# A change to a kernel

A Trainium2 kernel in raw Bass. Each change is traced through the code before it is run; then its result is given, and at the end why.

## The inputs

From the reference program:

~~~python
D_MODEL = 1024
BATCH = 1
SEQ = 256
DEPTH = 1
A_HEADS = 8
A_HEAD_DIM = 64
A_WIDTH = A_HEADS * A_HEAD_DIM
IDX_HEADS = 4
IDX_DIM = 64
TOPK_MAX = 256
B_HEADS = 8
B_NOPE_DIM = 64
B_ROPE_DIM = 32
B_QK_DIM = B_NOPE_DIM + B_ROPE_DIM
B_V_DIM = 64
B_WIDTH = B_HEADS * B_V_DIM
Q_LORA = 256
KV_LORA = 128
ROPE_THETA = 10000.0
REL_BUCKETS = 32
REL_MAX_DIST = 128
N_BRANCHES = 2
D_FF = 4 * D_MODEL
Q_BLOCK = 128
EPS = 1e-6
NEG_INF = -1e30
IN_SIZES = (A_WIDTH, A_HEAD_DIM, A_HEAD_DIM, IDX_HEADS * IDX_DIM, IDX_DIM, IDX_HEADS,
            Q_LORA, KV_LORA, B_ROPE_DIM, N_BRANCHES * D_MODEL)
D_IN = sum(IN_SIZES)
DEPTH_2 = 2
N_MIXERS = 2
N_HEADS = 16
HEAD_DIM = 64
ATTN_WIDTH = N_HEADS * HEAD_DIM
A_KV_HEADS = 2
A_WINDOW = 128
B_KV_HEADS = 2
CMP_BLOCK = 32
CMP_STRIDE = 16
CMP_HIDDEN = 256
SEL_BLOCK = 64
SEL_TOPK = 16
SEL_LOCAL = 2
B_WINDOW = 512
REL_MAX_DIST_2 = 1024
D_FF_2 = -(-(8 * D_MODEL) // (3 * 256)) * 256
BLOCK_Q = 128
SEL_QCHUNK = 64
RMS_EPS = 1e-6
def setup_inputs(seed=0):
    out = dict(first_inputs(seed))
    for name, value in second_inputs(seed + 1).items():
        if name != "x":
            out[name + "_2"] = value
    return out
def setup_inputs(seed=0):
    import zlib
    import numpy as np
    out = dict(_drawn_inputs(seed))
    spreads = {}
    factors = {'b_gate': 8.0,
     'q_latent_norm_g': 8.0,
     'kv_latent_norm_g': 8.0,
     'mlp_norm_g': 3.018,
     'attn_norm_2': 3.616,
     'a_b_qkv_2': 4.778,
     'a_sinks_2': 4.181,
     'b_cmp_pos_2': 4.162}
    for name, (base, spread) in spreads.items():
        noise = np.random.default_rng([zlib.crc32(name.encode()), seed]).standard_normal(out[name].shape)
        drawn = base * np.exp(spread * noise) if base else spread * noise
        out[name] = jnp.asarray(drawn.astype(out[name].dtype))
    for name, factor in factors.items():
        out[name] = (out[name] * factor).astype(out[name].dtype)
    return out
~~~

## The kernel

This version passes the check below. Parts that the changes do not touch are left out, as marked.

~~~python
import math
from contextlib import ExitStack
import numpy as np
import concourse.bass as bass
from concourse import mybir
from concourse.alu_op_type import AluOpType as ALU
F32 = mybir.dt.float32
F32R = mybir.dt.float32r
BF16 = mybir.dt.bfloat16
I32 = mybir.dt.int32
ACT = mybir.ActivationFunctionType
AX = mybir.AxisListType
P = 128
T = 256
NT = T // P
D = 1024
KC = D // P
HD = 64
# ... lines 19 to 22 left out
NB = 32
PERIOD = 3 * P
REPS = P + 1
NC = (T - 32) // 16 + 1
HID = 256
FF1 = 4096
FF2 = 2816
EPS = 1e-6
# ... lines 31 to 38 left out
COL = {}
_at = 0
for _n, _k in VECS:
    COL[_n] = _at
    _at += _k
NVEC = _at
# ... lines 45 to 54 left out
def shape_constants():
# ... lines 56 to 66 left out
    def onehot(dist, masked):
        oh = np.zeros((NB + 1, dist.size), np.float32)
        b = np.searchsorted(t2, np.maximum(dist, 0), side="right") - 1
        oh[b, np.arange(dist.size)] = 1.0
        oh[NB] = masked
# ... lines 72 to 81 left out
def weight_slots():
    slots, tiles, stage = [], [], {}
# ... lines 84 to 88 left out
        stage[name] = (len(slots), len(tiles))
    def plain(w, layer, kc0, kc, c0, cols, cuts=None):
# ... lines 91 to 131 left out
    for layer in range(2):
# ... lines 133 to 153 left out
SLOTS, TILES, STAGE = weight_slots()
def area(work, at, *shape):
    n = int(np.prod(shape))
    ap = work[:, at:at + n]
    names = "abcd"[:len(shape)]
    if len(shape) == 1:
        return ap
    return ap.rearrange(f"p ({' '.join(names)}) -> p {' '.join(names)}",
                        **{k: v for k, v in zip(names[1:], shape[1:])})
def build_program(nc, A, out):
    ctx = ExitStack()
    with ctx:
        def sb(name, shape, dt=F32, where=ctx):
            return where.enter_context(nc.sbuf_tensor(name, shape, dt))
        def sem(name):
            return ctx.enter_context(nc.semaphore(name))
# ... lines 170 to 176 left out
        hh = sb("hh", [P, KC, T], F32R)
        hl = sb("hl", [P, KC, T], F32R)
        ident = sb("ident_sb", [P, P])
        ones = sb("ones", [P, P])
        cols = sb("cols", [P, NVEC + 32])
# ... lines 182 to 184 left out
        var = sb("var", [P, T])
        rstd = sb("rstd", [P, T])
        rtmp = sb("rtmp", [P, T])
# ... lines 188 to 204 left out
        ang = sb("ang", [P, 3, NT, MR // 2])
        tab4 = sb("tab4", [P, 2, 8])
        rhs4 = sb("rhs4", [P, 4, 8])
        rhs4p = [sb(f"rhs4_part{i}", [P, 4, 8], BF16) for i in range(3)]
# ... lines 209 to 214 stand in the diff
        W = 22912
        s1 = ExitStack()
        work = sb("work", [P, W], where=s1)
        s1.close()
        s2 = ExitStack()
        sb("_before_y", [P, 18304], where=s2)
        yh = sb("yh", [P, KC, T], F32R, where=s2)
        yl = sb("yl", [P, KC, T], F32R, where=s2)
        s2.close()
        s7 = ExitStack()
# ... lines 225 to 230 stand in the diff
        cl = sb("cl", [P, 3, T], F32R, where=s5)
        s5.close()
        s3 = ExitStack()
        hidh = sb("hidh", [P, FF1 // P, T], F32R, where=s3)
        hidl = sb("hidl", [P, FF1 // P, T], F32R, where=s3)
# ... lines 236 to 243 left out
        qs = sb("qs", [P, 16, T], F32R, where=s6)
        kh = sb("kh", [P, 2, 2, T], F32R, where=s6)
        kl = sb("kl", [P, 2, 2, T], F32R, where=s6)
        s6.close()
        ctx.enter_context(nc.sbuf_tensor("_work_place", [P, W], F32))
# ... lines 249 to 254 stand in the diff
        aq = area(work, 7168, 4, T)
        ak = area(work, 8192, T)
        av = area(work, 8448, NT, HD)
        mq = area(work, 8576, MH, T)
        mk = area(work, 10624, MH, T)
# ... lines 260 to 267 left out
        relu_d = [area(work, 17792, 4, P), area(work, 16768, 4, T)]
        y_tok = area(work, 17792, HU, HD)
        vT = area(work, 20352, 4, T)
        craw = area(work, 21376, 2, HID)
        score = [area(work, 22400, T), area(work, 21376, T)]
# ... lines 273 to 278 stand in the diff
        y_tmp = area(work, 12672, HU, HD)
        c_hid = area(work, 13184, 2, 2, 2 * NC)
        c_v = area(work, 13334, 2, HD)
        gate48 = area(work, 13462, NT, 48)
        c_tmp = area(work, 21888, 3, 4 * 2 * NC)
# ... lines 284 to 286 left out
        psum = [ctx.enter_context(nc.psum_tensor(f"bank{i}", [P, 512], F32)) for i in range(8)]
        tables = nc.dram_tensor("bias_tables", [2, 16, REPS, PERIOD], F32, kind="Internal").ap()
        x_loaded = sem("x_loaded")
        consts = sem("consts_loaded")
# ... lines 291 to 296 left out
        lo_done = sem("tile_lo_done")
        tiles_done = sem("tiles_done")
        full = [sem(f"bank_full{i}") for i in range(8)]
# ... lines 300 to 311 stand in the diff
        hh_done = sem("h_hi_done")
        h_done = sem("h_pair_done")
        table_out = sem("table_in_sbuf")
# ... lines 315 to 317 left out
        ev_dve = sem("evacuated_by_dve")
# ... lines 319 to 347 left out
        e_done = sem("ffn_first_done")
        neg_row = sem("mask_row_written")
        v_done = sem("ffn_value_done")
        v_hi = sem("ffn_value_hi_done")
        v_free = sem("ffn_pair_done")
        glu_seq = sem("glu_order")
# ... lines 354 to 362 left out
        norm_done_c = sem("latents_normalised")
# ... lines 364 to 366 left out
        N_VEC, N_CONST, N_LATE = 12, 9, 7
        block = ctx.enter_context(nc.Block())
        def tile_view(ring, n):
            _, kc, _, _, width = TILES[n]
            return ring[n % HL][:, 0:kc * width].rearrange("p (k n) -> p k n", k=kc)
        def raw_view(n):
            s, kc, pitch, c0, width = TILES[n]
# ... lines 374 to 379 left out
        UNITS = []
        for t in range(NT):
            UNITS.append(dict(name="mla", t=t, nk=P * (t + 1), scale=MQ ** -0.5, y=4,
# ... lines 383 to 385 left out
                              bias=lambda h, t=t: causal[t][:, :].unsqueeze(1).broadcast_to([P, 2, P * (t + 1)])))
        for t in range(NT):
            UNITS.append(dict(name="dsa", t=t, nk=P * (t + 1), scale=HD ** -0.5, y=0,
# ... lines 389 to 391 left out
                              bias=lambda h, t=t: bias1[t][:, h:h + 3:2, :]))
        for g in range(2):
            for t in range(NT):
                UNITS.append(dict(name="swa", t=t, nk=P * (t + 1), scale=HD ** -0.5, y=4 * g, sink=g,
# ... lines 396 to 398 left out
                                  bias=lambda h, t=t, g=g: bias2[:, 8 * g + h:8 * g + h + 3:2, P * (1 - t):T]))
        for g in range(2):
            for t in range(NT):
                for w in range(2):
                    u = dict(name=("slc", "win")[w], t=t, nk=P * (t + 1), scale=HD ** -0.5, branch=1 + w, g=g,
# ... lines 404 to 406 left out
                             bias=lambda h, t=t, g=g: bias2[:, 8 * g + h:8 * g + h + 3:2, P * (1 - t):T])
                    u["first"] = w == 0
                    UNITS.append(u)
                UNITS.append(dict(name="cmp", t=t, nk=NC, scale=HD ** -0.5, branch=0, g=g, first=False, y=4 * g,
# ... lines 411 to 413 left out
                                  bias=lambda h, t=t, g=g: biasC[:, t, :, 8 * g + h:8 * g + h + 3:2]
# ... lines 415 to 423 left out
        def s_out(u, k):
            if UNITS[u]["name"] == "cmp":
                return s_full(u, k)[:, :, NC * UNITS[u]["g"]:NC * UNITS[u]["g"] + NC]
            return s_full(u, k)
        def t_out(u, k):
            C, rows = (UNITS[u]["nk"] + P - 1) // P, min(P, UNITS[u]["nk"])
            return psum[T_BANK + k % 2][0:rows, 0:2 * C * P].rearrange("p (j c q) -> p j c q", j=2, c=C)
# ... lines 431 to 437 stand in the diff
        NORM = {}
        for i, n in enumerate(["attn", "mlp", "mid", "attn2_0", "ffn2_0", "attn2_1", "ffn2_1", "final"]):
            NORM[n] = i
        PAIR = {n: i for i, n in enumerate(n for n in NORM if n != "mid")}
        SUM_OF = {"mlp": "out", "mid": "ff2", "ffn2_0": "wo0", "attn2_1": "down0", "ffn2_1": "wo1", "final": "down1"}
        SUMMED = list(SUM_OF)
        SQ_AT, _n = {}, 0
# ... lines 445 to 456 stand in the diff
            return 2 + i % 2
        def x_ready(pe_or, name, fc):
            pe_or.wait_ge(x_done, 8 * RES[name] + fc + 1)
        fills = [0] * 8
        filled = {}
        @block.tensor
        def _(pe):
# ... lines 464 to 474 left out
                pe.matmul(o, ah, bl, start=False, stop=False)
                return pe.matmul(o, al, bh, start=False, stop=stop)
            def feature_tile(n, o, xh, xl, kc0=0, start=True, stop=True, norm=None, ready=None):
# ... lines 478 to 485 stand in the diff
                             start and k == 0, stop and k == kc - 1)
                return mm
            def token_tile(n, outs, xh, xl, c0, width, kc0=0):
# ... lines 489 to 502 left out
            def tile_ready(n, more=0):
                pe.wait_ge(lo_done, n + 1 + more)
            def half(b, j=0):
                return psum[b][:, T * j:T * j + T]
# ... lines 507 to 545 left out
            feature_tile(n, half(0), hh, hl, norm="attn").then_inc(tiles_done, 1)
            for j in range(2):
                tile_ready(n + 1 + j)
                open_bank(5 + j, ev[f"iq{j}"])
                feature_tile(n + 1 + j, half(5 + j), hh, hl).then_inc(tiles_done, 1)
                if j == 0:
                    to_rows("av", 0, 64, 64, 1, ev["ak"])
                    pe.wait_ge(consts, 16 * N_CONST)
                    pe.wait_ge(neg_row, 1)
                    for w in range(2):
                        b = (1, 3)[w]
# ... lines 557 to 568 stand in the diff
            feature_tile(n + 3, half(7)[0:TILES[n + 3][4], :], hh, hl).then_inc(tiles_done, 1)
            for j in range(2):
                tile_ready(n + 4 + j)
                open_bank(j, ev[f"cq{j}"])
                feature_tile(n + 4 + j, half(j), hh, hl).then_inc(tiles_done, 1)
# ... lines 574 to 583 left out
            def step_sums(c):
                for t in range(NT):
                    rows, width = (64, 16) if t == 0 else (P, 32)
# ... lines 587 to 640 left out
            for b in range(8):
                src, name = (q_full, "qT") if b < 4 else (k_full, "kT")
# ... lines 643 to 685 left out
            def rows_to_columns(u):
# ... lines 687 to 691 left out
                src = y_acc if "branch" in UNITS[u] else y_tok
# ... lines 693 to 718 left out
            for fc in range(KC):
# ... lines 720 to 728 left out
                mm.then_inc(tiles_done, 1)
            def square_projection(name, xh, xl, ready):
                for fc in range(KC):
# ... lines 732 to 734 left out
                    feature_tile(m, half(fc % 2), xh, xl, ready=ready if fc == 0 else None).then_inc(tiles_done, 1)
# ... lines 736 to 742 left out
            def up_tiles(i, n0, more, name, count=8):
                for j in range(count):
                    tile_ready(n0 + j, more)
# ... lines 746 to 754 stand in the diff
                for j in range(8):
                    tile_ready(n0 + j, more)
                    if j % 2 == 0:
                        pe.wait_ge(v_free, 2 + CHUNK0["ff1"] + 8 * (j // 2) + 8)
                    if j < 2:
                        pe.wait_ge(e_done, 2 + CHUNK0["ff1"] + FF1 // P - 1 + j)
                        pe.wait_ge(x_done, 8 * RES["ff2"] + 2 * i + j - 1)
                    feature_tile(n0 + j, half(j % 2), hidh, hidl, 8 * (j // 2), j < 2, j >= 6).then_inc(tiles_done, 1)
            def down_tiles(i, n0, more, name):
                for j in range(4):
                    tile_ready(n0 + j, more)
# ... lines 766 to 774 stand in the diff
            main_variance("mlp")
            for b in range(2):
                pe.wait_ge(*released[b])
            stage_loop("ff1", lambda i, n0, more: up_tiles(i, n0, more, "ff1"))
# ... lines 779 to 782 left out
            for layer in range(2):
# ... lines 784 to 786 left out
                for j in range(8):
                    tile_ready(n + j)
                    open_bank(j % 2, ev[f"{tag}q{j}"])
                    feature_tile(n + j, half(j % 2), hh, hl, norm=f"attn2_{layer}" if j == 0 else None)\
                        .then_inc(tiles_done, 1)
# ... lines 792 to 802 left out
                else:
# ... lines 804 to 815 left out
                    for kv in range(2):
                        for j in range(4):
# ... lines 818 to 822 left out
                            for k in range(4):
                                jp = 4 * j + k
                                at = slice(2 * NC * jp, 2 * NC * (jp + 1))
# ... lines 826 to 830 left out
                    for kv in range(2):
                        for f in range(2):
                            at = 2 * NC * (2 * kv + f)
# ... lines 834 to 861 left out
                name = f"gu{layer}"
                stage_loop(name, lambda i, n0, more: up_tiles(i, n0, more, name))
                up_tiles(5, ST[name] + 40, 0, name, 4)
                name = f"down{layer}"
                stage_loop(name, lambda i, n0, more: down_tiles(i, n0, more, name))
# ... lines 867 to 873 stand in the diff
                    mm = pe.transpose(psum[4 + b][:, P * k:P * k + P],
                                      bigc[:, 4 * (b % 2) + k, P * (b // 2):P * (b // 2) + P], ident[:, :])
                close_bank(mm, f"xo{b}", 4 + b)
        @block.scalar
        def _(act):
            ordered = [0]
            next_hi = [0]
            def step(ins):
                ordered[0] += 1
                ins.then_inc(act_seq, 1)
            def settled():
                act.wait_ge(act_seq, ordered[0])
            def split_high(n, turn=0, more=0):
                slot = TILES[n][0]
                act.wait_ge(raw_full[slot % RAW], 32 * (slot // RAW + 1) + turn)
                if n >= HL:
                    act.wait_ge(tiles_done, n - HL + 1 + more)
                act.activation(tile_view(w_hi, n), raw_view(n), ACT.Copy).then_inc(hi_done, 1)
# ... lines 892 to 898 left out
            def half(b, j=0):
                return psum[b][:, T * j:T * j + T]
            act.dma_start(ident[:, :], A["c_ident"]).then_inc(ident_in, 16)
            loads = [(rows_b[:, :], A["b_cmp_pos_2"][0].rearrange("v (j a) d -> (v j) (a d)", a=2))]
            at = 0
            for name, k in VECS:
                src = A[name]
                src = src.rearrange("(k p) -> k p", p=P) if len(src.shape) == 1 else src.rearrange("l (k p) -> (l k) p", p=P)
# ... lines 907 to 909 left out
            for dst, src in loads:
                act.dma_start(dst, src).then_inc(vecs_in, 16)
            def square_x(name, wait):
                act.preload_act_table_set("natural_log_exp_and_others")
                if name in SUMMED:
                    act.wait_ge(x_done, wait + 8)
                    act.activation(bigc[:, 7, :], x[:, 7, :], ACT.Square).then_inc(squares, 1)
                    return
                for j in range(4):
# ... lines 919 to 931 stand in the diff
                square_x(name, wait)
                root(VARI[name])
                if name not in ("mid", "final"):
# ... lines 935 to 940 stand in the diff
            act.activation(hbg[:, :], cols[:, COL["b_gate"]:COL["b_gate"] + 16], ACT.Copy, scale=0.5).then_inc(e_done, 2)
            act.wait_ge(e_done, 2)
            def both_halves(dst, src, bias=None):
# ... lines 944 to 954 left out
            for j in range(2):
                tile(n + 1 + j)
                act.activation(iq[:, j, :], half(5 + j), ACT.Copy).then_inc(ev_act, 1)
                if j == 0:
                    for w in range(2):
                        act.wait_ge(*filled[f"tables{w}"])
# ... lines 961 to 977 left out
            def bias_sums(c):
                for t in range(NT):
                    a = 2 * (t + 1)
                    act.wait_ge(*filled[f"steps{c}{t}"])
# ... lines 982 to 988 left out
            act.activation(cqf[:, 2, :], half(0), ACT.Copy).then_inc(ev_act, 1)
            tile(n + 7)
            act.activation(vT[0:MR, 2, :], psum[1][0:MR, 0:T], ACT.Copy).then_inc(ev_act, 1)
            act.wait_ge(*ev["ckv"])
            act.wait_ge(h_done, 4)
# ... lines 994 to 996 left out
            for j in range(4):
                tile(n + 8 + j)
                act.activation(aq[:, j, :], half(4 + j), ACT.Copy).then_inc(ev_act, 1)
# ... lines 1000 to 1005 stand in the diff
            for i in range(2):
                act.wait_ge(norm_done_c, i + 1)
                a, b = ((0, 2), (2, 3))[i]
                act.activation(ch[:, a:b, :], bigc[:, 3 + a:3 + b, :], ACT.Copy).then_inc(cx_hi, 1)
            def gate(j):
                m = ST["gate_a"] + j if j < 6 else ST["gate_b"] + j - 6
                tile(m)
                act.activation(gates[:, j, :], half(0), ACT.Tanh, scale=0.5, bias=hbg[:, j:j + 1]).then_inc(gate_e, 1)
# ... lines 1014 to 1020 left out
            for j in range(2):
                tile(ST["uq"] + j)
                for t in range(NT):
                    act.activation(q_full[:, t, 4 * j:4 * j + 4, :],
                                   psum[4 + 2 * j + t][:, 0:384].rearrange("p (h d) -> p h d", h=4), ACT.Copy).then_inc(ev_act, 1)
# ... lines 1026 to 1069 left out
            def take_columns(u):
                    U = UNITS[u]
                    act.wait_ge(*filled[f"Y{u}"])
                    act.activation(yh[:, U["y"]:U["y"] + 4, P * U["t"]:P * U["t"] + P],
                                   psum[Y_BANK][:, :].rearrange("p (c q) -> p c q", c=4), ACT.Copy).then_inc(y_hi, 1)
            for u in range(4):
                unit(u, (8 + 2 * u, 9 + 2 * u))
            for fc in range(KC):
                prefetch(ST["branch"] + fc + 3)
                act.wait_ge(m_sum, fc + 1)
                act.activation(hh[:, fc, :], bigc[:, fc, :], ACT.Copy, scale=0.5).then_inc(m_hi, 1)
            prefetch(ST["out"] + KC + 2)
            norm("mlp", 8 * RES["out"])
            def up_tiles(i, n0, turn, more, name, count=8):
                for j in range(count):
                    split_high_ahead(n0 + j, turn, more)
                    act.wait_ge(tiles_done, n0 + j + 1 + more)
                    if name == "ff1":
                        c = CHUNK0[name] + 8 * i + j
                        act.wait_ge(v_done, c + 1)
                        act.activation(e_buf[:, j % 2, :], half(j % 2), ACT.Relu).then_inc(e_done, 1)
# ... lines 1091 to 1097 stand in the diff
                    act.activation(hidh[:, bass.ds(local, 1), :], v_buf[:, (j if name == "ff1" else j // 2) % 2, :].unsqueeze(1),
                                   ACT.Copy).then_inc(v_hi, 1)
            looping = [False]
            def split_high_ahead(n, turn, more):
# ... lines 1102 to 1123 left out
            for layer in range(2):
                norm(f"attn2_{layer}", 8 * RES[("mid", "down0")[layer]])
                n = ST[("qkv", "nsa")[layer]]
                for j in range(8):
                    tile(n + j)
                    for e in range(2):
                        r = slice(HD * e, HD * e + HD)
                        if layer == 0:
                            bias = cols[r, COL["a_b_qkv_2"] + j:COL["a_b_qkv_2"] + j + 1]
# ... lines 1133 to 1146 left out
                else:
                    for kv in range(2):
                        tile(n + 8 + kv)
                        for g in range(2):
                            for a in range(2):
                                src = psum[4 + kv][HD * g:HD * g + HD, a:a + 1]
                                src = bass.AP(tensor=src.tensor, offset=src.offset, ap=[src.ap[0], [2, 16], [16, NC]])
# ... lines 1154 to 1168 left out
                    act.activation(vT[0:48, 2, :], psum[0][0:48, 0:T], ACT.Copy).then_inc(ev_act, 1)
                    act.wait_ge(*filled["g48"])
                    act.activation(gate48[:, :, :], psum[1][:, 0:96].rearrange("p (t n) -> p t n", t=NT), ACT.Exp,
                                   scale=-1.0).then_inc(g48_e, 1)
                    for kv in range(2):
                        for j in range(4):
                            tile(ST["cmp"] + 4 * kv + j)
                        act.activation(craw[0:2 * NC, kv, :], psum[6 + kv][0:2 * NC, 0:HID], ACT.Copy).then_inc(ev_act, 1)
                    act.wait_ge(*filled["chid"])
                    act.activation(c_hid[:, :, :, :], psum[5][:, 0:8 * NC].rearrange("p (v f c) -> p v f c", v=2, f=2),
                                   ACT.Copy).then_inc(ev_act, 1)
                    def gelu_exp():
                        act.wait_ge(cg_in, 1)
                        act.activation(c_tmp[:, 1, :], c_tmp[:, 0, :], ACT.Exp, scale=-2.0 * math.sqrt(2.0 / math.pi)).then_inc(cg_e, 1)
                    def compressed_keys():
                        act.wait_ge(*filled["ck"])
                        for i in range(2):
                            ins = act.activation(ckh[HD * i:HD * i + HD, :, :], psum[T_BANK][0:HD, 0:2 * NC]
                                                 .rearrange("p (g c) -> p g c", g=2), ACT.Copy)
# ... lines 1188 to 1196 stand in the diff
                stage_loop(f"down{layer}", only_splits(4))
            norm("final", 8 * RES["down1"])
        @block.vector
        def _(dve):
            ordered = [0]
            next_lo = [0]
            def step(ins):
                ordered[0] += 1
                ins.then_inc(dve_seq, 1)
            def settled():
                dve.wait_ge(dve_seq, ordered[0])
            def split_low(n, more=0):
                dve.wait_ge(hi_done, n + 1 + more)
# ... lines 1210 to 1215 left out
            def tile(n):
                prefetch(n + 3)
                dve.wait_ge(tiles_done, n + 1)
            def half(b, j=0):
                return psum[b][:, T * j:T * j + T]
# ... lines 1221 to 1227 stand in the diff
                dve.tensor_copy(x[:, 2 * b:2 * b + 2, :], psum[4 + b][:, :].rearrange("p (k t) -> p k t", k=2)).then_inc(x_done, 2)
            dve.wait_ge(*filled["cols"])
            dve.tensor_copy(cols[:, :], psum[0][:, 0:NVEC + 32]).then_inc(ev_dve, 1)
# ... lines 1231 to 1237 stand in the diff
                settled()
                step(dve.scalar_tensor_tensor(out=rtmp[:, :], in0=rtmp[:, :], scalar=-0.5, in1=var[:, :],
                                              op0=ALU.mult, op1=ALU.mult))
                settled()
                step(dve.scalar_tensor_tensor(out=rstd[:, :], in0=rtmp[:, :], scalar=1.5, in1=rstd[:, :],
                                              op0=ALU.add, op1=ALU.mult))
# ... lines 1244 to 1250 stand in the diff
                for j in range(4):
                    for k in (2 * j, 2 * j + 1):
                        g = NORM_G[name] if g0 is None else g0
                        ins = dve.scalar_tensor_tensor(out=bigc[:, k, :], in0=x[:, k, :], scalar=cols[:, g + k:g + k + 1],
                                                       in1=rstd[:, :], op0=ALU.mult, op1=ALU.mult)
                        if k % 2 == 0:
                            step(ins)
                        else:
                            ins.then_inc(norm_done, 1)
                    if j and name != "final":
                        low(j - 1)
                if name != "final":
                    low(3)
            def key_steps(c):
                for t in range(NT):
                    if c:
                        dve.wait_ge(*filled[f"steps{c - 1}{t}"])
                    rows = 64 * (t + 1)
                    dve.tensor_tensor(steps[t][0:rows, :, :],
                                      pos_f[0:rows, P * t:P * t + P].unsqueeze(1).broadcast_to([rows, 16, P]),
                                      thrG[0:rows, 16 * c:16 * c + 16].unsqueeze(2).broadcast_to([rows, 16, P]), ALU.is_ge)\
# ... lines 1272 to 1277 stand in the diff
            dve.wait_ge(thr_in, 16)
            settled()
            dve.tensor_scalar(thrG[:, :], pos_f[:, T:T + 64], thr[:, 0:1], None, ALU.add).then_inc(thr_done, 1)
# ... lines 1281 to 1318 left out
            def take_largest(t, first, last):
                nk = P * (t + 1)
                for r in range(first, last):
                    src = score[t] if r == 0 else picked[t]
# ... lines 1323 to 1400 left out
            for j in range(2):
                tile(ST["ukv"] + j)
                for t in range(NT):
                    src = psum[4 + 2 * j + t][:, :].rearrange("p (h d) -> p h d", h=4)
# ... lines 1405 to 1422 left out
            for t in range(NT):
                qr = q_full[:, t, :, MN:MQ]
                rope(qr, qr, MH)
                kr = krb[:, t:t + 1, :]
# ... lines 1427 to 1448 left out
                    dve.scalar_tensor_tensor(out=s, in0=s_out(u, k), scalar=-U["scale"], in1=U["bias"](h),
                                             op0=ALU.mult, op1=ALU.subtract).then_inc(s_read, 1)
# ... lines 1451 to 1513 left out
            for fc in range(KC):
                tile(ST["branch"] + fc)
                b = fc % 2
                for a in range(2):
                    j = 8 * a + fc
                    dve.scalar_tensor_tensor(out=gates[:, j, :], in0=gates[:, j, :], scalar=1.0, in1=half(b, a),
                                             op0=ALU.add, op1=ALU.mult).then_inc(merged, 1)
                dve.wait_ge(merged, 2 * fc + 2)
                dve.tensor_tensor(bigc[:, fc, :], gates[:, fc, :], gates[:, 8 + fc, :], ALU.add).then_inc(m_sum, 1)
                dve.wait_ge(m_hi, fc + 1)
                dve.scalar_tensor_tensor(out=hl[:, fc, :], in0=bigc[:, fc, :], scalar=0.5, in1=hh[:, fc, :].bitcast(F32),
                                         op0=ALU.mult, op1=ALU.subtract).then_inc(m_pair, 1)
            def square_projection(name, bias=None):
                for fc in range(KC):
                    tile(ST[name] + fc)
                    if bias is None:
                        ins = dve.tensor_tensor(x[:, fc, :], half(fc % 2), x[:, fc, :], ALU.add)
                    else:
# ... lines 1532 to 1537 stand in the diff
            looping = [False]
            def split_low_ahead(n, more):
                if looping[0]:
                    split_low(n + 3, more)
# ... lines 1542 to 1553 left out
            def up_tiles(i, n0, more, name, count=8):
                for j in range(count):
                    split_low_ahead(n0 + j, more)
                    if name == "ff1":
                        c = CHUNK0[name] + 8 * i + j
                        dve.wait_ge(e_done, 2 + c + 1)
                        dve.wait_ge(v_free, c + 1)
# ... lines 1561 to 1575 stand in the diff
                for f in range(2):
                    dve.wait_ge(tiles_done, n0 + 7 + f + more)
                    xf = x[:, bass.ds(2 * i + f, 1), :]
                    dve.tensor_tensor(xf, half(f).unsqueeze(1), xf, ALU.add).then_inc(x_done, 1)
            def down_tiles(i, n0, more):
                for f in range(2):
                    split_low_ahead(n0 + 2 * f, more)
                    split_low_ahead(n0 + 2 * f + 1, more)
                    dve.wait_ge(tiles_done, n0 + 2 * f + 2 + more)
                    xf = x[:, bass.ds(2 * i + f, 1), :]
                    dve.tensor_tensor(xf, half(f).unsqueeze(1), xf, ALU.add).then_inc(x_done, 1)
# ... lines 1587 to 1589 left out
            for k in range(KC):
                dve.scalar_tensor_tensor(out=x[:, k, :], in0=x[:, k, :],
                                         scalar=cols[:, COL["final_norm_g"] + k:COL["final_norm_g"] + k + 1],
                                         in1=rstd[:, :], op0=ALU.mult, op1=ALU.mult).then_inc(x_done, 1)
            for layer in range(2):
                norm(f"attn2_{layer}")
                n = ST[("qkv", "nsa")[layer]]
                for j in range(8):
                    tile(n + j)
                    for e in range(2):
# ... lines 1600 to 1602 left out
                        if layer == 0:
                            bias = cols[a, COL["a_b_qkv_2"] + j:COL["a_b_qkv_2"] + j + 1]
# ... lines 1605 to 1636 left out
                else:
# ... lines 1638 to 1664 left out
                    def gelu():
# ... lines 1666 to 1680 left out
                        dve.tensor_tensor(ch4, ch4, ct[1], ALU.mult).then_inc(cg, 1)
                    def compressed():
# ... lines 1683 to 1688 left out
                        ins.then_inc(ev_dve, 1)
                        dve.wait_ge(*filled["cv"])
                        dve.tensor_copy(c_v[0:NC, :, :], psum[T_BANK + 1][0:NC, 0:2 * HD].rearrange("p (g d) -> p g d", g=2)).then_inc(ev_dve, 1)
                    def between_nsa(u):
                        if u == 8:
                            gelu()
                        if u == 9:
                            compressed()
                    dve.wait_ge(bias2_in, 32)
# ... lines 1698 to 1704 stand in the diff
                stage_loop(f"down{layer}", down_tiles)
            norm("final", COL["final_norm_2"])
            for b in range(4):
                dve.wait_ge(*filled[f"xo{b}"])
# ... lines 1709 to 1714 stand in the diff
            for i in range(4):
                pool.dma_start(pos_i[NB * i:NB * i + NB, T:T + 64], pos[0:1, 64 * i:64 * i + 64].broadcast_to([NB, 64]))\
                    .then_inc(pos_loaded, 16)
            pool.dma_start(pos_i[:, T + 64:T + 64 + NT], pos[0, :].rearrange("(t p) -> p t", p=P),
# ... lines 1719 to 1724 left out
            for i in range(4):
                pool.dma_start(tab4[NB * i + 1:NB * i + NB, 1, :], A["rel_bias"][0:NB - 1, :]).then_inc(tab_in, 16)
# ... lines 1727 to 1731 left out
            for dst, src in loads:
                pool.dma_start(dst, src).then_inc(consts, 16)
# ... lines 1734 to 1749 left out
            def load_bias(w):
                src = bass.AP(tensor=tables.tensor, offset=tables.offset + (w * 16 * REPS + 1) * PERIOD - P,
# ... lines 1752 to 1769 left out
            def sum_squares(name):
                m, stage = SUMMED.index(name), SUM_OF[name]
# ... lines 1772 to 1835 left out
def kernel(**inputs):
# ... lines 1837 to 1840 left out
    for name, value in [*inputs.items(), *(("c_" + k, v) for k, v in CONST.items())]:
        a = np.ascontiguousarray(value)
        arrays[name + "_in"] = a
        A[name] = nc.dram_tensor(name + "_in", a.shape, mybir.dt.from_np(a.dtype), kind="ExternalInput").ap()
# ... lines 1845 to 1848 left out
~~~

## The check

Each version is built for the chip and then run in the instruction-level simulator with its race detector on. The run must end, and the outputs must be finite and agree with the reference within bounds. A version can fail by a data race, a semaphore race, a deadlock, NaN or inf, wrong values, a read of memory that it has not written, or a refusal by the build. The simulator fills memory that was never written with NaN and refuses most reads of bytes that still belong to an earlier tile. The race detector takes semaphore waits and drains, with what follows from them, as order. Queue order serves between TensorE's matmuls and transposes, except in the row-tile case below; on another engine it does not order a compute instruction's write after an earlier compute instruction's read, whatever the distance. It also counts as data races, when nothing orders them, two engines on one PSUM bank and 32-partition quadrant, reads included; two matmuls from different row tiles of one tiling mode into one bank and quadrant; and two Pool instructions in which different Q7 cores both read or both write the same 16 partitions, the cores being counted from each operand's start partition. A wait on an engine's compute instruction covers its earlier compute instructions. Most reads of SBUF or PSUM bytes last written under another tensor's name are refused, padding included.

## Change 1, to the kernel above

~~~diff
--- before.py
+++ after.py
@@ -209,6 +209,7 @@
         ckh = sb("ckh", [P, 2, NC], F32R)
         ckl = sb("ckl", [P, 2, NC], F32R)
         krb = sb("krb", [P, NT, MR])
+        eps = sb("eps_col", [P, 1])
         iw = sb("iw", [P, NT, 4])
         max8 = sb("max8", [P, 8])
         max8_free = sb("credit_place", [P, 1])
@@ -225,6 +226,11 @@
         sb("_before_steps", [P, 18304], where=s7)
         steps = [sb(f"steps{t}", [P, 16, P], BF16, where=s7) for t in range(NT)]
         s7.close()
+        s8 = ExitStack()
+        sb("_before_onehot", [P, 2704], where=s8)
+        oh_up = sb("oh_up", [P, 512], BF16, where=s8)
+        t33p = [sb(f"table_part{i}", [P, 16], BF16, where=s8) for i in range(3)]
+        s8.close()
         s5 = ExitStack()
         sb("_before_c", [P, 2560], where=s5)
         ch = sb("ch", [P, 3, T], F32R, where=s5)
@@ -249,6 +255,7 @@
         gates = area(work, 0, 16, T)
         oh = area(work, 0, 3, 512)
         t33 = area(work, 1536, 16)
+        rest33 = area(work, 3008, 16)
         table_sb = area(work, 1552, 2, PERIOD)
         rows_a = area(work, 2576, P)
         bias1 = [area(work, 4096, HU, P), area(work, 5120, HU, T)]
@@ -273,6 +280,7 @@
         picked = [area(work, 22656, T), area(work, 21632, T)]
         e_buf = area(work, 16384, 2, T)
         v_buf = area(work, 16896, 2, T)
+        g_buf = area(work, 17408, 2, T)
         bias2 = area(work, 0, 16, T)
         v2 = area(work, 22400, 2, NT, P)
         y_acc = area(work, 12160, HU, HD)
@@ -300,12 +308,14 @@
         act_seq = sem("act_order")
         dve_seq = sem("dve_order")
         pool_seq = sem("pool_order")
+        eps_in = sem("eps_written")
         pool_ready = sem("pool_constants")
         x_done = sem("x_chunk_done")
         q_hi = sem("query_or_key_hi_done")
         squares = sem("squares_done")
         sq_one = sem("chunk_squared")
         sq_sum = sem("squares_summed")
+        ln_done = sem("variance_log_done")
         var_done = sem("variance_done")
         rstd_raw = sem("rstd_started")
         norm_done = sem("normalised")
@@ -431,7 +441,7 @@
         EVA = (["ak", "iq0", "tables0", "tables1", "biasC", "iq1", "ik", "cq0", "cq1", "ckv", "krT", "aq0", "aq1", "aq2", "aq3",
                 "uq00", "uq01", "uq10", "uq11", "qT0", "qT1", "qT2", "qT3"]
                + ["svT", "kcmp", "vcmp", "vslcT", "vwinT", "g48T", "craw0", "craw1", "chid"])
-        EVD = ["cols", "av", "iw", "kr", "ukv00", "ukv01", "ukv10", "ukv11", "kT0", "kT1", "kT2", "kT3",
+        EVD = ["cols", "oh_up", "av", "iw", "kr", "ukv00", "ukv01", "ukv10", "ukv11", "kT0", "kT1", "kT2", "kT3",
                *[f"sq{i}" for i in range(8)], "sk", "sv", *[f"nq{i}" for i in range(8)],
                "kslc", "kwin", "vslc", "vwin", "g48", "ck", "cv", "xo0", "xo1", "xo2", "xo3"]
         ev = {n: (ev_act, i + 1) for i, n in enumerate(EVA)} | {n: (ev_dve, i + 1) for i, n in enumerate(EVD)}
@@ -445,12 +455,21 @@
         for name in NORM:
             SQ_AT[name] = _n
             _n += 1 if name in SUMMED else 4
+        VARW = [(n, {"cq": 256, "ckv": 128}.get(n, D)) for n in
+                ["attn", "cq", "ckv", "mlp", "mid", "attn2_0", "ffn2_0", "attn2_1", "ffn2_1", "final"]]
+        LATE = {"ffn2_0": "wo0", "ffn2_1": "wo1"}
+        LATE_OF = {v: k for k, v in LATE.items()}
+        H_AT, ND_AT, _n, _m = {}, {}, 0, 0
+        for name in PAIR:
+            H_AT[name], ND_AT[name] = _n, _m
+            _n += 8 if name in LATE else 4
+            _m += 0 if name in LATE else 4
         FF_NORM = {"ff1": "mlp", "gu0": "ffn2_0", "gu1": "ffn2_1"}
         NORM_G = {"attn": COL["attn_norm_g"], "mlp": COL["mlp_norm_g"], "attn2_0": COL["attn_norm_2"],
                   "ffn2_0": COL["ffn_norm_2"], "attn2_1": COL["attn_norm_2"] + 8, "ffn2_1": COL["ffn_norm_2"] + 8}
         RES = {"out": 1, "ff2": 2, "mid": 3, "wo0": 4, "down0": 5, "wo1": 6, "down1": 7}
         CHUNK0 = {"ff1": 0, "gu0": FF1 // P, "gu1": FF1 // P + FF2 // P}
-        GLU0 = {"gu0": 1, "gu1": 1 + FF2 // P}
+        GLU0 = {"gu0": 3, "gu1": 3 + 3 * (FF2 // P)}
         LOOP = {"ff1": (8, 3, 1, 1024), "ff2": (8, 3, 1, 256), "gu0": (8, 5, 0, 512), "gu1": (8, 5, 0, 512),
                 "down0": (4, 3, 1, 256), "down1": (4, 3, 1, 256)}
         def norm_var_bank(i):
@@ -478,8 +497,10 @@
                 kc = TILES[n][1]
                 wh, wl = tile_view(w_hi, n), tile_view(w_lo, n)
                 for k in range(kc):
-                    if norm is not None and k % 2 == 0:
-                        pe.wait_ge(h_done, 4 * PAIR[norm] + k // 2 + 1)
+                    if norm in LATE:
+                        pe.wait_ge(h_done, H_AT[norm] + k + 1)
+                    elif norm is not None and k % 2 == 0:
+                        pe.wait_ge(h_done, H_AT[norm] + k // 2 + 1)
                     if ready is not None:
                         pe.wait_ge(*ready(k))
                     mm = mm3(o, wh[:, k, :], wl[:, k, :], xh[:, kc0 + k, :], xl[:, kc0 + k, :],
@@ -557,12 +578,14 @@
                         open_bank(b, ev[f"tables{w}"])
                         mm = pe.matmul(psum[b][0:16, 0:PERIOD], t33[0:NB + 1, :], oh[0:NB + 1, w, 0:PERIOD], start=True, stop=True)
                         close_bank(mm, f"tables{w}", b)
+                    pe.wait_ge(*ev["oh_up"])
                     open_bank(4, ev["biasC"])
                     for t in range(NT):
                         for c in range(NC):
                             at = P * t - 16 * c + 225
-                            mm = pe.matmul(psum[4][:, 16 * (NC * t + c):16 * (NC * t + c) + 16],
-                                           oh[0:NB + 1, 2, at:at + P], t33[0:NB + 1, :], start=True, stop=True)
+                            for i in range(3):
+                                mm = pe.matmul(psum[4][:, 16 * (NC * t + c):16 * (NC * t + c) + 16],
+                                               oh_up[0:NB + 1, at:at + P], t33p[i][0:NB + 1, :], start=(i == 0), stop=(i == 2))
                     close_bank(mm, "biasC", 4)
             tile_ready(n + 3)
             open_bank(7, ev["ik"])
@@ -746,9 +769,9 @@
                     if name == "ff1":
                         pe.wait_ge(e_done, 8 * i + j + 1)
                     elif j % 2 == 0:
-                        pe.wait_ge(glu_seq, GLU0[name] + 4 * i + j // 2)
+                        pe.wait_ge(glu_seq, GLU0[name] - 2 + 12 * i + 3 * (j // 2))
                     else:
-                        pe.wait_ge(v_done, 2 + CHUNK0[name] + 4 * i + j // 2)
+                        pe.wait_ge(glu_seq, GLU0[name] + 12 * i + 3 * (j // 2))
                     feature_tile(n0 + j, half(j % 2), hh, hl, norm=FF_NORM[name] if j == 0 else None)\
                         .then_inc(tiles_done, 1)
             def ff2_tiles(i, n0, more):
@@ -766,9 +789,9 @@
                     pe.wait_ge(v_free, 2 + CHUNK0["gu" + name[-1]] + 11 * (j % 2) + 11)
                     if j % 2 == 0:
                         if j == 0:
-                            pe.wait_ge(glu_seq, GLU0["gu" + name[-1]] + FF2 // P)
+                            pe.wait_ge(glu_seq, GLU0["gu" + name[-1]] + 3 * (FF2 // P) - 2)
                         else:
-                            pe.wait_ge(v_done, 2 + CHUNK0["gu" + name[-1]] + FF2 // P)
+                            pe.wait_ge(glu_seq, GLU0["gu" + name[-1]] + 3 * (FF2 // P))
                         pe.wait_ge(x_done, 8 * RES[name] + 2 * i + j // 2 - 1)
                     feature_tile(n0 + j, half(j // 2), hidh, hidl, 11 * (j % 2), j % 2 == 0, j % 2 == 1)\
                         .then_inc(tiles_done, 1)
@@ -867,7 +890,7 @@
                 for b in range(2):
                     released[b] = (x_done, 8 * RES[name] + 7 + b)
             main_variance("final")
-            pe.wait_ge(norm_done, 4 * PAIR["final"] + 4)
+            pe.wait_ge(norm_done, ND_AT["final"] + 4)
             for b in range(4):
                 open_bank(4 + b, ev[f"xo{b}"])
                 for k in range(4):
@@ -919,13 +942,14 @@
                     act.wait_ge(x_done, wait + 2 * (j + 1))
                     act.activation(bigc[:, 2 * j:2 * j + 2, :], x[:, 2 * j:2 * j + 2, :], ACT.Square).then_inc(squares, 1)
             def root(i):
-                act.wait_ge(var_done, i)
-                step(act.activation(rstd[:, :], var[:, :], ACT.Ln))
-                settled()
+                name, width = VARW[i - 1]
+                act.wait_ge(*filled[f"var_{name}"])
+                act.activation(rstd[:, :], half(2), ACT.Ln, scale=1.0 / width, bias=eps[:, :]).then_inc(ln_done, 1)
+                act.wait_ge(ln_done, i)
                 act.activation(rstd[:, :], rstd[:, :], ACT.Exp, scale=-0.5).then_inc(rstd_raw, 1)
             def high(name):
                 for j in range(4):
-                    act.wait_ge(norm_done, 4 * PAIR[name] + j + 1)
+                    act.wait_ge(norm_done, ND_AT[name] + j + 1)
                     act.activation(hh[:, 2 * j:2 * j + 2, :], bigc[:, 2 * j:2 * j + 2, :], ACT.Copy).then_inc(hh_done, 1)
             VARI = {n: i + 1 for i, n in enumerate(["attn", "cq", "ckv", "mlp", "mid", "attn2_0", "ffn2_0", "attn2_1", "ffn2_1", "final"])}
             def norm(name, wait):
@@ -935,6 +959,7 @@
                     high(name)
             square_x("attn", 0)
             prefetch(3)
+            act.wait_ge(eps_in, 1)
             root(1)
             high("attn")
             act.wait_ge(*ev["cols"])
@@ -1000,6 +1025,7 @@
                 if j == 1:
                     act.preload_act_table_set("natural_log_exp_and_others")
                     root(2)
+                    act.wait_ge(norm_done_c, 1)
                     root(3)
                     bias_sums(1)
             act.wait_ge(table_st, 32)
@@ -1091,7 +1117,8 @@
                     elif j % 2 == 0:
                         c = CHUNK0[name] + 4 * i + j // 2
                         act.wait_ge(v_done, c + 1)
-                        act.activation(e_buf[:, (j // 2) % 2, :], half(0), ACT.Sigmoid).then_inc(e_done, 1)
+                        act.wait_ge(glu_seq, GLU0[name] + 1 + 12 * i + 3 * (j // 2))
+                        act.activation(e_buf[:, (j // 2) % 2, :], g_buf[:, (j // 2) % 2, :], ACT.Sigmoid).then_inc(e_done, 1)
                         continue
                     act.wait_ge(v_done, 2 + c + 1)
                     local = (8 * i + j) if name == "ff1" else (4 * i + j // 2)
@@ -1188,9 +1215,15 @@
                         ins.then_inc(q_hi, 1)
                     for u in range(8, 20):
                         unit(u, also={8: gelu_exp, 9: compressed_keys}.get(u))
+                name = f"ffn2_{layer}"
                 for fc in range(KC):
                     prefetch(ST[f"wo{layer}"] + fc + 3)
-                norm(f"ffn2_{layer}", 8 * RES[f"wo{layer}"])
+                    if fc == KC - 1:
+                        square_x(name, 8 * RES[f"wo{layer}"])
+                    act.wait_ge(x_done, 8 * RES[f"wo{layer}"] + fc + 1)
+                    act.activation(hh[:, fc, :], x[:, fc, :], ACT.Copy,
+                                   scale=cols[:, NORM_G[name] + fc:NORM_G[name] + fc + 1]).then_inc(hh_done, 1)
+                root(VARI[name])
                 name = f"gu{layer}"
                 stage_loop(name, lambda i, n0, turn, more: up_tiles(i, n0, turn, more, name))
                 up_tiles(5, ST[name] + 40, 0, 0, name, 4)
@@ -1221,7 +1254,7 @@
             def small(ap, shape):
                 return ap.broadcast_to(shape)
             dve.memset(rtmp[:, 0:1], 0.0).then_inc(v_done, 2)
-            dve.memset(rtmp[:, 1:2], 0.0).then_inc(glu_seq, 1)
+            dve.memset(rtmp[:, 1:2], 0.0).then_inc(glu_seq, 3)
             dve.memset(t33[NB:NB + 1, :], NEG).then_inc(neg_row, 1)
             for b in range(4):
                 dve.wait_ge(*filled[f"xT{b}"])
@@ -1231,7 +1264,7 @@
             dve.wait_ge(*ev["cols"])
             VARN = {n: i + 1 for i, n in enumerate(["attn", "cq", "ckv", "mlp", "mid", "attn2_0", "ffn2_0", "attn2_1", "ffn2_1", "final"])}
             def root(name, width):
-                dve.wait_ge(*filled[f"var_{name}"])
+                dve.wait_ge(ln_done, VARN[name])
                 dve.tensor_scalar(var[:, :], half(2), 1.0 / width, EPS, ALU.mult, ALU.add).then_inc(var_done, 1)
                 dve.wait_ge(rstd_raw, VARN[name])
                 step(dve.tensor_tensor(rtmp[:, :], rstd[:, :], rstd[:, :], ALU.mult))
@@ -1244,7 +1277,7 @@
                 settled()
             def norm(name, g0=None):
                 def low(j):
-                    dve.wait_ge(hh_done, 4 * PAIR[name] + j + 1)
+                    dve.wait_ge(hh_done, H_AT[name] + j + 1)
                     dve.tensor_tensor(hl[:, 2 * j:2 * j + 2, :], bigc[:, 2 * j:2 * j + 2, :],
                                       hh[:, 2 * j:2 * j + 2, :].bitcast(F32), ALU.subtract).then_inc(h_done, 1)
                 root(name, D)
@@ -1272,6 +1305,17 @@
                        .then_inc(steps_d, 1)
             prefetch(3)
             norm("attn")
+            dve.wait_ge(consts, 16 * N_CONST)
+            dve.wait_ge(neg_row, 1)
+            src = t33[0:NB + 1, :]
+            for i in range(3):
+                step(dve.tensor_copy(t33p[i][0:NB + 1, :], src))
+                settled()
+                if i < 2:
+                    step(dve.tensor_tensor(rest33[0:NB + 1, :], src, t33p[i][0:NB + 1, :], ALU.subtract))
+                    settled()
+                    src = rest33[0:NB + 1, :]
+            dve.tensor_copy(oh_up[0:NB + 1, :], oh[0:NB + 1, 2, :]).then_inc(ev_dve, 1)
             dve.wait_ge(pos_loaded, 16 * 7)
             step(dve.tensor_copy(pos_f[:, :], pos_i[:, :]))
             dve.wait_ge(consts, 16 * N_CONST)
@@ -1532,6 +1576,18 @@
                         ins = dve.scalar_tensor_tensor(out=x[:, fc, :], in0=half(fc % 2), scalar=cols[:, bias + fc:bias + fc + 1],
                                                        in1=x[:, fc, :], op0=ALU.add, op1=ALU.add)
                     ins.then_inc(x_done, 1)
+                    if name in LATE_OF:
+                        if fc:
+                            late_low(name, fc - 1)
+                        if fc == KC - 1:
+                            late_low(name, fc)
+            def late_low(stage, k):
+                name = LATE_OF[stage]
+                g = NORM_G[name] + k
+                dve.wait_ge(hh_done, H_AT[name] + k + 1)
+                dve.wait_ge(x_done, 8 * RES[stage] + k + 1)
+                dve.scalar_tensor_tensor(out=hl[:, k, :], in0=x[:, k, :], scalar=cols[:, g:g + 1],
+                                         in1=hh[:, k, :].bitcast(F32), op0=ALU.mult, op1=ALU.subtract).then_inc(h_done, 1)
             square_projection("out")
             prefetch(ST["ff1"] + 2)
             norm("mlp")
@@ -1561,15 +1617,19 @@
                         dve.tensor_tensor(v_buf[:, j % 2, :], e_buf[:, j % 2, :], e_buf[:, j % 2, :], ALU.mult).then_inc(v_done, 1)
                     elif j % 2 == 0:
                         c = CHUNK0[name] + 4 * i + j // 2
-                        q = GLU0[name] + 4 * i + j // 2
-                        e = e_buf[:, (j // 2) % 2, :]
+                        q = GLU0[name] + 12 * i + 3 * (j // 2)
+                        e, g, v = (b[:, (j // 2) % 2, :] for b in (e_buf, g_buf, v_buf))
+                        dve.wait_ge(tiles_done, n0 + j + 1 + more)
+                        dve.tensor_tensor(g, half(0), rstd[:, :], ALU.mult).then_inc(glu_seq, 1)
+                    else:
+                        dve.wait_ge(glu_seq, q + 1)
                         dve.wait_ge(e_done, 2 + c + 1)
-                        dve.tensor_tensor(e, half(0), e, ALU.mult).then_inc(glu_seq, 1)
-                    else:
+                        dve.tensor_tensor(e, e, g, ALU.mult).then_inc(glu_seq, 1)
                         dve.wait_ge(tiles_done, n0 + j + 1 + more)
-                        dve.wait_ge(glu_seq, q + 1)
                         dve.wait_ge(v_free, c + 1)
-                        dve.tensor_tensor(v_buf[:, (j // 2) % 2, :], half(1), e, ALU.mult).then_inc(v_done, 1)
+                        dve.tensor_tensor(v, half(1), rstd[:, :], ALU.mult).then_inc(glu_seq, 1)
+                        dve.wait_ge(glu_seq, q + 3)
+                        dve.tensor_tensor(v, v, e, ALU.mult).then_inc(v_done, 1)
             def ff2_tiles(i, n0, more):
                 for j in range(8):
                     split_low_ahead(n0 + j, more)
@@ -1698,7 +1758,7 @@
                     units(8, 19, between_nsa)
                 square_projection(f"wo{layer}", COL["a_b_o_2"] if layer == 0 else None)
                 prefetch(ST[f"gu{layer}"] + 2)
-                norm(f"ffn2_{layer}")
+                root(f"ffn2_{layer}", D)
                 name = f"gu{layer}"
                 stage_loop(name, lambda i, n0, more: up_tiles(i, n0, more, name))
                 up_tiles(5, ST[name] + 40, 0, name, 4)
@@ -1709,6 +1769,7 @@
                 dve.tensor_copy(y_out[:, b // 2, 512 * (b % 2):512 * (b % 2) + 512], psum[4 + b][:, :]).then_inc(ev_dve, 1)
         @block.gpsimd
         def _(pool):
+            pool.memset(eps[:, :], EPS).then_inc(eps_in, 1)
             pool.memset(ones[:, :], 1.0).then_inc(pool_ready, 1)
             pos = A["positions"]
             pool.dma_start(pos_i[:, 0:T], pos.broadcast_to([P, T])).then_inc(pos_loaded, 16)
~~~

### Trace

1. Hunks in order.
- Storage: new `eps`; `oh_up` and `t33p` (bf16) at float 2704; `rest33` at 3008; `g_buf` at 17408.
- Semaphores: `eps_in`, `ln_done`.
- Tables: `oh_up` enters EVD second; new `VARW`, `LATE`, `H_AT`, `ND_AT`; GLU0 becomes 3 and 69.
- PE: late norms wait on `h_done` per chunk; biasC becomes three bf16 matmuls in bank 4; gu and down bank waits move to `glu_seq`; final uses `ND_AT`.
- ACT: `root` takes Ln straight from bank 2; one wait before `root(3)`; sigmoid reads `g_buf`; the wo stage writes `hh` from x times gain.
- DVE: `root` waits `ln_done`; table split; `late_low`; new GLU order; ffn2 runs only `root`.
- Pool: memset of `eps`.

2. Places at float 2704. `oh_up` is 1024 bytes, so 2704..2960. Three 32-byte parts end at 2984; even padded to 64 bytes each they end at 3008, where `rest33` takes 3008..3024. `rows_a` ends at 2576+128 = 2704 and `table_sb` at 2320. `ch` starts at 2560 and covers this range, but it is written after `norm_done_c`, which follows `var_cq`, filled by PE after biasC. `gates` comes later still. Of the areas printed, none live at that time collides; lines 260 to 267 are left out.

3. Who writes what biasC reads? DVE waits `consts` and `neg_row`, then writes `t33p[0]`, `rest33`, `t33p[1]`, `rest33`, `t33p[2]`, each with `step` and `settled`, then `oh_up` with `ev_dve`. The order of increments is cols (1), oh_up (2), av (3), as in EVD. PE waits `ev["oh_up"]`, which covers the earlier writes. Rows 0:33 are both written and read. Columns: `at` runs from 1 (t=0, c=14) to 353 (t=1, c=0), ending at 481, below 512.

4. Values of biasC. A one-hot is exact in bf16, and three bf16 parts hold an fp32 value. `start=(i == 0)` clears the bank's bits, but earlier 16-column groups are complete, and the Trainium skill's PSUM page says only bits, not data, are cleared. Each group opens, adds twice and ends before the next, so the sums stand.

5. Could the early `consts` wait lock? DVE now waits before it writes `pos_f`. The const DMAs come from Pool; lines 1719 to 1731 are partly out. The printed loop `pool.dma_start(dst, src).then_inc(consts, 16)` shows no wait on DVE. Nothing printed makes a cycle.

6. `root`, bank 2. ACT waits `filled[var_…]`, reads `half(2)` and increments `ln_done`; DVE waits `ln_done` before reading the same bank, so the two reads do not meet. `var_done` then follows both reads, and a PE refill that waits on DVE's read covers ACT's too. Exp in place waits `ln_done` i. `eps` is written by Pool and waited for through `eps_in` once.

7. The removed `var_done` wait also kept ACT's Ln from overwriting `rstd` under DVE readers. Each norm:
- cq: `high("attn")` waited `norm_done` 4.
- ckv: the new `norm_done_c` 1.
- mlp: `norm_done_c` 2, waited for by the `ch` copies.
- mid: `high("mlp")` waited 8.
- attn2_0: `square_x` waits `x_done` 32, past the scaling by `rstd`.
- ffn2_0: `high("attn2_0")`.
- attn2_1: the new readers are the GLU multiplies; ACT's last odd trip waits `v_done`, which comes after both.
- ffn2_1 and final repeat this. All are closed.

8. Counts. `H_AT`: attn 0, mlp 4, attn2_0 8, ffn2_0 12, attn2_1 20, ffn2_1 24, final 32. `hh_done` and `h_done` rise by 4, 4, 4, 8, 4, 8, which matches. `ND_AT` final is 16, and five norms of four give 20, the PE's value.

9. Late chunks. At fc=0 DVE adds x and increments `x_done`; at fc=1 it adds, then `late_low(0)` waits `hh_done` 13 and `x_done` 33. ACT at fc=0 waits 33 and writes `hh[:,0]`. At fc=7 ACT does `square_x` (`x_done` 40), then chunk 7; DVE runs `late_low` 6 and 7. Is there a cycle through `prefetch`? DVE's trip fc needs the high part of tile fc+3, made by ACT after its chunk fc-1, which needs only DVE's trip fc-1 add. No cycle. Old readers of `hh` and `hl` on PE are qkv/nsa matmuls, ahead of wo, where matmuls finish in order; `x_done` and `tiles_done` carry that.

10. The ACT Copy has a `[P,1]` scale from `cols`, which the skill's ScalarE page allows as a pointer operand. The split uses x times gain on both engines, and `rstd` is applied per token to gate and value after the matmul; the algebra is the same.

11. GLU counts, pair p of gu0, q = 3+3p. Increments: q+1 after g (bank 0 read), q+2 after e·g, q+3 after v (bank 1 read). PE even needs the previous g: 3+3(p-1)+1 = 1+3p, the written value. PE odd needs the previous v: 3+3p, the written value. At p=0 the initial 3 serves both. At i=2, j=4, p=10: even waits 31, the g of p=9. The last p=21 ends at 69; down waits 67 and 69. gu1 starts at 69, which agrees.

12. GLU buffers. ACT waits q+1 before reading `g_buf`; DVE waits `e_done` before e·g. Rewriting `g_buf[p%2]` follows DVE's own wait for q+3 of pair p-2 and that pair's `e_done`, so both readers are ordered. `e_buf` rewrite: ACT's `v_done` c+1 means pair p-2 is finished. `v_buf`: the `v_free` wait precedes the first write; v·e waits q+3, which covers e and v. Each DVE op has one PSUM input.

13. `g_buf` spans 17408..17920, after `v_buf` (17408) and before `yh` (18304); `hidl` ends at 16384. It is written under `work` before it is read, after PE's gu tile, so attention readers on PE are past.

14. GLU deadlock test: DVE's odd trip needs the high part of the next tile, which ACT makes after its sigmoid, which needs only g from the even trip. It proceeds.

15. No fault is found. The riskiest new access is Ln writing `rstd` without `var_done`; `act.wait_ge(norm_done_c, 1)` closes the one case with no older wait. Left-out uses of old counts and areas remain the doubt. The forecast is a pass.

Verdict before the run: it passes the check (chance of passing: 80 in 100).

### Result

The version passed the check.

## Why change 1 passed

A near version failed with a data race:

~~~text
PsumBankConflict: PSUM bank conflict (core 0): Activation READ(bank2) and the earlier DVE READ(bank2) both use PSUM bank 2, partitions 0-31, and nothing orders them: the earlier instruction is DVE instruction #13 and engine Activation is only synchronized with DVE instructions through #7.
[cut]
~~~

From that version to this one:

~~~diff
--- before.py
+++ after.py
@@ -316,4 +316,5 @@
         sq_one = sem("chunk_squared")
         sq_sum = sem("squares_summed")
+        ln_done = sem("variance_log_done")
         var_done = sem("variance_done")
         rstd_raw = sem("rstd_started")
@@ -943,9 +944,7 @@
             def root(i):
                 name, width = VARW[i - 1]
-                if i > 1:
-                    act.wait_ge(var_done, i - 1)
                 act.wait_ge(*filled[f"var_{name}"])
-                step(act.activation(rstd[:, :], half(2), ACT.Ln, scale=1.0 / width, bias=eps[:, :]))
-                settled()
+                act.activation(rstd[:, :], half(2), ACT.Ln, scale=1.0 / width, bias=eps[:, :]).then_inc(ln_done, 1)
+                act.wait_ge(ln_done, i)
                 act.activation(rstd[:, :], rstd[:, :], ACT.Exp, scale=-0.5).then_inc(rstd_raw, 1)
             def high(name):
@@ -1027,4 +1026,5 @@
                     act.preload_act_table_set("natural_log_exp_and_others")
                     root(2)
+                    act.wait_ge(norm_done_c, 1)
                     root(3)
                     bias_sums(1)
@@ -1265,5 +1265,5 @@
             VARN = {n: i + 1 for i, n in enumerate(["attn", "cq", "ckv", "mlp", "mid", "attn2_0", "ffn2_0", "attn2_1", "ffn2_1", "final"])}
             def root(name, width):
-                dve.wait_ge(*filled[f"var_{name}"])
+                dve.wait_ge(ln_done, VARN[name])
                 dve.tensor_scalar(var[:, :], half(2), 1.0 / width, EPS, ALU.mult, ALU.add).then_inc(var_done, 1)
                 dve.wait_ge(rstd_raw, VARN[name])
~~~

The risk is PSUM bank 2. ACT's `root` now reads the variance there (`act.activation(rstd[:, :], half(2), ACT.Ln, ...)`), and DVE's `root` still reads `half(2)` with `dve.tensor_scalar(var[:, :], half(2), ...)`. The check's rule counts two engines on one bank and quadrant as a race, reads included.

The line that holds is `dve.wait_ge(ln_done, VARN[name])`. ACT increments `ln_done` with its Ln, so DVE reads only after that read is complete. It also inherits PE's fill, since ACT waited `filled[f"var_{name}"]` first.

In the near version both engines waited only on `filled[f"var_{name}"]`; ACT's `if i > 1: act.wait_ge(var_done, i - 1)` ordered it behind the previous norm, not this one. The message fits: Activation READ(bank2) against DVE instruction #13, with ACT synchronized only through #7. The pair is likely the Ln and the `tensor_scalar` of the first root, where no `var_done` wait applied.

The kernel before the change had `act.wait_ge(var_done, i)` in ACT's `root`, which also put the Ln behind DVE's earlier readers of `rstd`. Removing it exposes `rstd`, which ACT overwrites; the near version's wait for `i - 1` did not cover those readers. `act.wait_ge(norm_done_c, 1)` covers ckv; older waits such as `norm_done` 8 and `x_done` 32 cover the others. The near run shows nothing about this hazard.

The PSUM skill page measured ScalarE-read with VectorE-read on one bank and quadrant as a real collision.

On a chip. No chip run of this version is shown, and a pass in the simulator leaves that open.

The trace in hindsight. Step 6 decided it: it named the two bank 2 reads and the `ln_done` wait that separates them. Step 15 ranked `rstd` as riskiest instead; the near run broke on bank 2, though both are closed.

Step 14 is false in "which needs only g from the even trip": the Sigmoid also follows `act.wait_ge(v_done, c + 1)`, the value of pair p-2. That comes from an earlier DVE odd trip, so no cycle arises. Its "next tile" is also loose: `split_low_ahead` works on tile `n + 3`. Step 12's "Each DVE op has one PSUM input" is false as written: the e·g and v·e multiplies have none, so the true statement is at most one, and the conclusion stands.

The recounts agree: `H_AT` 0, 4, 8, 12, 20, 24, 32; 20 for the final `norm_done`; GLU 31, 67 and 69; columns 1 to 481.

Steps 2 and 5 rested partly on left-out lines, and step 2's 64-byte padding was a guess; the pass settles both for the simulator.

To carry over. When a second engine is made to read a PSUM bank and quadrant that another engine still reads, check that a semaphore wait or a drain, or what follows from them, orders the two reads themselves; waiting on the same producer is not enough. If an old wait goes too, list the readers of the buffer it protected, here `rstd`.
